# A change to a kernel

A Trainium2 kernel in Tile. Each change is traced through the code before it is run; then its result is given, and at the end why.

## The inputs

From the reference program:

~~~python
D_MODEL = 1024
BATCH = 1
SEQ = 2048
DEPTH = 2
D_MIX = D_MODEL
DN_HEADS = 4
DN_DK = 128
DN_DV = 128
DN_CONV = 4
DN_CHUNK = 64
DN_WIDTH = DN_HEADS * DN_DV
DN_KEY_WIDTH = DN_HEADS * DN_DK
GLA_HEADS = 4
GLA_DK = 64
GLA_DV = 128
GLA_GATE_RANK = 16
GLA_TAU = 16.0
GLA_CHUNK = 16
GLA_WIDTH = GLA_HEADS * GLA_DV
GLA_KEY_WIDTH = GLA_HEADS * GLA_DK
IN_SIZES = (DN_KEY_WIDTH, DN_KEY_WIDTH, DN_WIDTH,
            DN_WIDTH,
            DN_HEADS, DN_HEADS,
            GLA_KEY_WIDTH, GLA_KEY_WIDTH, GLA_WIDTH,
            GLA_WIDTH,
            GLA_GATE_RANK)
D_IN_PROJ = 3 * 512 + 512 + 4 + 4 + 256 + 256 + 512 + 512 + 16
DEEPNORM_ALPHA = (2.0 * DEPTH) ** 0.25
DEEPNORM_BETA = (8.0 * DEPTH) ** -0.25
NORM_EPS = 1e-6
kernel_name = "hymba_style_gdn_gla_deepnorm"
_drawn_inputs = setup_inputs
def setup_inputs(seed: int = 0) -> dict:
    key = jax.random.key(seed)
    ks = jax.random.split(key, 12)
    f32 = jnp.float32
    x = jax.random.normal(ks[0], (BATCH, SEQ, D_MODEL), f32)
    col_scale = jnp.concatenate([
        jnp.ones((2 * DN_KEY_WIDTH,), f32),
        jnp.full((DN_WIDTH,), DEEPNORM_BETA, f32),
        jnp.ones((DN_WIDTH + 2 * DN_HEADS + 2 * GLA_KEY_WIDTH,), f32),
        jnp.full((GLA_WIDTH,), DEEPNORM_BETA, f32),
        jnp.ones((GLA_WIDTH + GLA_GATE_RANK,), f32)])
    w_in = jax.random.normal(ks[1], (DEPTH, D_MODEL, D_IN_PROJ), f32) * (D_MODEL ** -0.5) * col_scale
    conv_w = jax.random.normal(ks[2], (DEPTH, DN_CONV, DN_KEY_WIDTH * 2 + DN_WIDTH), f32) * (DN_CONV ** -0.5)
    dn_a_log = jnp.log(jax.random.uniform(ks[3], (DEPTH, DN_HEADS), f32, 1.0, 16.0))
    dt = jnp.exp(jax.random.uniform(ks[4], (DEPTH, DN_HEADS), f32, math.log(1e-3), math.log(1e-1)))
    dn_dt_bias = dt + jnp.log(-jnp.expm1(-dt))
    gla_gate_w2 = jax.random.normal(ks[5], (DEPTH, GLA_GATE_RANK, GLA_KEY_WIDTH), f32) * (GLA_GATE_RANK ** -0.5)
    gla_gate_b = 0.1 * jax.random.normal(ks[6], (DEPTH, GLA_KEY_WIDTH), f32)
    dn_norm_g = 1.0 + 0.02 * jax.random.normal(ks[7], (DEPTH, DN_DV), f32)
    gla_norm_g = 1.0 + 0.02 * jax.random.normal(ks[8], (DEPTH, GLA_DV), f32)
    w_out = jax.random.normal(ks[9], (DEPTH, D_MIX, D_MODEL), f32) * (D_MIX ** -0.5) * DEEPNORM_BETA
    ln_g = 1.0 + 0.02 * jax.random.normal(ks[10], (DEPTH, D_MODEL), f32)
    ln_b = 0.02 * jax.random.normal(ks[11], (DEPTH, D_MODEL), f32)
    return {"x": x, "w_in": w_in, "conv_w": conv_w, "dn_a_log": dn_a_log,
            "dn_dt_bias": dn_dt_bias, "gla_gate_w2": gla_gate_w2, "gla_gate_b": gla_gate_b,
            "dn_norm_g": dn_norm_g, "gla_norm_g": gla_norm_g, "w_out": w_out,
            "ln_g": ln_g, "ln_b": ln_b}
def setup_inputs(seed=0):
    import zlib
    import numpy as np
    out = dict(_drawn_inputs(seed))
    spreads = {}
    factors = {'gla_gate_b': 5.837, 'dn_norm_g': 8.0, 'gla_norm_g': 8.0}
    for name, (base, spread) in spreads.items():
        noise = np.random.default_rng([zlib.crc32(name.encode()), seed]).standard_normal(out[name].shape)
        drawn = base * np.exp(spread * noise) if base else spread * noise
        out[name] = __import__('jax').numpy.asarray(drawn.astype(out[name].dtype))
    for name, factor in factors.items():
        out[name] = (out[name] * factor).astype(out[name].dtype)
    return out
~~~

## The kernel

This version passes the check below. Parts that the changes do not touch are left out, as marked.

~~~python
import math
from contextlib import ExitStack
from functools import partial
import concourse.bass as bass
import concourse.tile as tile
from concourse import mybir
from concourse._compat import with_exitstack
F32 = mybir.dt.float32
F32R = mybir.dt.float32r
U8 = mybir.dt.uint8
AF = mybir.ActivationFunctionType
ALU = mybir.AluOpType
AX = mybir.AxisListType
PSUM = bass.MemoryType.PSUM
DRAM = bass.MemoryType.DRAM
P = 128
D = 1024
KT = D // P
BLK = 512
NC = BLK // P
HALF = 1024
NB = HALF // BLK
NCH = HALF // P
EPS = 1e-6
TAU = 16.0
Q0, K0, V0, Z0, B0, GQ0, GK0, GV0, GZ0, GR0 = 0, 512, 1024, 1536, 2048, 2056, 2312, 2568, 3080, 3592
SLOTS = {"xt": 4, "wh": 3, "wl": 3, "wr": 2, "oT": 10, "kT": 3, "kd": 3, "dec": 2, "U": 2, "Nn": 2, "lf": 2, "g4": 4,
         "qT": 2, "vb": 2, "raw": 2, "y": 3, "o": 2, "cc": 4, "ncc": 2, "sk": 2, "rk": 4, "sqq": 2, "ssd": 2, "rsd": 2,
         "ssq": 2, "rs": 2, "edec": 2, "bst": 2, "bmv": 2, "rst": 2, "nb": 2, "U32": 2}
BANKS = {"pj": 2, "tr": 3, "ch": 2, "mg": 1}
LEVELS_BLOCK = (64, 32, 16)
LEVELS_MASK = (8, 4, 2, 1)
@with_exitstack
def hymba_trunk(ctx: ExitStack, tc, x, w_in, conv_w, dn_a_log, dn_dt_bias, gla_gate_w2, gla_gate_b,
# ... lines 35 to 40 left out
    cp = ctx.enter_context(tc.tile_pool(name="cp", bufs=1))
    sb = ctx.enter_context(tc.tile_pool(name="sb", bufs=2))
    ps = ctx.enter_context(tc.tile_pool(name="ps", bufs=2, space=PSUM))
    dr = ctx.enter_context(tc.tile_pool(name="dr", bufs=2, space=DRAM))
    uid = [0]
    def T(shape, tag, dt=F32):
        uid[0] += 1
        return sb.tile(shape, dt, tag=tag, name=f"{tag}_{uid[0]}", bufs=SLOTS.get(tag, 1))
    def PS(shape, tag):
        uid[0] += 1
        return ps.tile(shape, F32, tag=tag, name=f"{tag}_{uid[0]}", bufs=BANKS[tag])
    def C(shape, name, dt=F32):
        return cp.tile(shape, dt, tag=name, name=name)
    def small(w, tag):
        return T([P, w], tag)
    ident = C([P, P], "ident")
    tri = C([P, P], "tri")
    strict = C([P, P], "strict")
    ones = C([P, P], "ones")
# ... lines 60 to 66 left out
    mhalf = C([P, 8], "mhalf")
# ... lines 68 to 74 left out
    lmask = {}
# ... lines 76 to 89 left out
        lmask[s] = m
# ... lines 91 to 105 left out
    qpad = [C([P, NC, 2, 64], f"qpad{i}") for i in range(2)]
    for t in qpad:
        nc.gpsimd.memset(t, 0.0)
    cw = C([P, 48], "cw")
    cwh = C([P, 48], "cwh")
    gd = C([P, 1], "gd")
# ... lines 112 to 120 left out
    def bc(ap, n):
        return ap.unsqueeze(2).to_broadcast([ap.shape[0], ap.shape[1], n])
    def load_w(src, n_k, width_parts, k0=0):
        raw = T([P, n_k, sum(w for _, w in width_parts)], "wr")
        o = 0
        for c0, w in width_parts:
            nc.sync.dma_start(raw[:, :, o:o + w],
                              src[k0 * P:(k0 + n_k) * P, c0:c0 + w].rearrange("(k p) c -> p k c", p=P))
            o += w
        hi = T([P, n_k, o], "wh", F32R)
        nc.scalar.copy(hi, raw)
        lo = T([P, n_k, o], "wl", F32R)
        nc.vector.tensor_tensor(out=lo, in0=raw, in1=hi.bitcast(F32), op=ALU.subtract)
        return hi, lo
    def load_group(l, c0):
        return load_w(w_in[l], KT, [(c0, P)])
    later, anchor, tables = [], [], []
    def issue_after(ins, prev):
        tc.add_manual_dep(ins.ins, prev.ins.name,
                          mybir.DependencyInfo(mybir.DependencyClass.NoSync, mybir.DependencyReason.DATA),
                          reason="order")
    def run_later():
        while later:
            later.pop(0)()
    def proj_group(w, xtb):
        hi, lo = w
        xh, xl = xtb
        acc = PS([P, BLK], "pj")
        for k in range(KT):
            nc.tensor.matmul(acc, hi[:, k, :], xh[:, k, :], start=(k == 0), stop=False)
            nc.tensor.matmul(acc, hi[:, k, :], xl[:, k, :], start=False, stop=False)
        for k in range(KT):
            nc.tensor.matmul(acc, lo[:, k, :], xh[:, k, :], start=False, stop=(k == KT - 1))
        return acc
    def load_row(src, t):
        row = T([P, D], "g4")
        nc.sync.dma_start(row, src[t:t + P, :])
        return row
    def prep_xt(rows):
        hi = T([P, KT, BLK], "xt", F32R)
        lo = T([P, KT, BLK], "xt", F32R)
# ... lines 162 to 172 left out
    def layer_params(l):
        nc.gpsimd.memset(halo, 0.0)
        cwr = T([48, P], "Tb")
        nc.sync.dma_start(cwr, conv_w[l].rearrange("k (g p) -> (k g) p", p=P))
        pt = PS([P, 48], "tr")
        nc.tensor.transpose(pt, cwr, ident[:48, :48])
        nc.vector.tensor_copy(cw, pt)
        nc.vector.tensor_scalar(out=cwh, in0=cw, scalar1=0.5, scalar2=None, op0=ALU.mult)
        nc.sync.dma_start(gd, dn_norm_g[l].rearrange("(p o) -> p o", o=1))
        nc.sync.dma_start(gg, gla_norm_g[l].rearrange("(p o) -> p o", o=1))
        raw = T([50, 256], "Y")
        w2, bias = gla_gate_w2[l], gla_gate_b[l].rearrange("(o e) -> o e", o=1)
        for r, w in ((0, w2), (16, bias), (17, w2), (33, bias), (34, w2)):
# ... lines 186 to 194 left out
        nc.vector.tensor_scalar(out=nega, in0=nega, scalar1=-1.0, scalar2=None, op0=ALU.mult)
    def load_v(l, p, with_small, between=lambda: None):
        parts = [(GV0 + 256 * p, 256)]
        if with_small:
            parts += [(GR0, 16), (B0, 8)]
        ws = []
        for k0, n in (((0, 3), (3, 3), (6, 2)) if with_small else ((0, 4), (4, 4))):
            h, lo = load_w(w_in[l], n, parts, k0)
            between()
            ws += [(h[:, i, :], lo[:, i, :]) for i in range(n)]
        return ws
    def proj_v(ws, xtb, b, sm):
        wd = ws[0][0].shape[-1]
        v = T([P, NC, 256], "g4")
# ... lines 209 to 221 left out
    def dn_gates(sm):
        W = NCH * 4
# ... lines 224 to 234 left out
        nc.scalar.activation(e, e, AF.Exp, scale=-1.0)
# ... lines 236 to 252 left out
        grow = dr.tile([NCH, 4, P], F32, tag="gr", name=f"gr_{uid[0]}", bufs=2)
        nc.sync.dma_start(grow.rearrange("c h t -> (c h) t"), row)
        return (beta, eg), (ngc, grow)
    def dn_decay(cums, n, decd):
        ngc, grow = cums
        h, b = divmod(n, NB)
        d = T([P, NC, P], "dec")
        nc.sync.dma_start(d, grow[b * NC:(b + 1) * NC, h, :].unsqueeze(0).to_broadcast([P, NC, P]))
        nc.gpsimd.affine_select(out=d, in_=d, pattern=[[0, NC], [1, P]], base=0, channel_multiplier=-1,
                                compare_op=ALU.is_ge, fill=-1e30)
        for c in range(NC):
            i = (b * NC + c) * 4 + h
            r = nc.scalar.activation(d[:, c, :], d[:, c, :], AF.Exp, bias=ngc[:, i:i + 1])
            if n == 0 and c == 0:
                issue_after(r, anchor[-1])
        nc.sync.dma_start(decd[n].rearrange("p (c t) -> p c t", c=NC), d)
    def gla_split(sm):
        hi, lo, gr = sm[:, :, 0:16], sm[:, :, 17:33], sm[:, :, 34:50]
        nc.scalar.copy(hi.bitcast(F32R), gr)
        nc.vector.tensor_tensor(out=lo, in0=gr, in1=hi, op=ALU.subtract)
        nc.vector.tensor_copy(gr, hi)
    def gla_gates(sm, p, b):
        pt = PS([50, NC, P], "tr")
# ... lines 276 to 282 left out
        nc.scalar.activation(a, pz, AF.Abs)
        issue_after(nc.scalar.activation(a, a, AF.Exp, scale=-1.0), tables[-1])
        nc.scalar.activation(a, a, AF.Ln, bias=1.0)
        nc.vector.scalar_tensor_tensor(out=a, in0=pz, scalar=0.0, in1=a, op0=ALU.min, op1=ALU.subtract)
        B = T([P, BLK], "lf")
        for c in range(NC):
            cs = slice(c * P, (c + 1) * P)
            nc.vector.tensor_tensor_scan(out=B[:, cs], data0=ones, data1=a[:, cs], initial=0.0,
                                         op0=ALU.mult, op1=ALU.add)
        return B
    def finish_head(o, gain):
        pt = PS([P, NC, P], "ch")
        for c in range(NC):
            tc.keep_in_program_order(nc.tensor.transpose(pt[:, c, :], o[:, c, :], ident))
        oT = T([P, BLK], "oT")
        nc.scalar.activation(oT, pt.rearrange("p c t -> p (c t)"), AF.Copy, scale=gain)
        return oT
    def gla_qk(pq, pk):
        qT = T([P, BLK], "qT")
        kT = T([P, BLK], "kT")
        nc.scalar.activation(qT, pq, AF.Copy, scale=0.125)
        nc.scalar.copy(kT, pk)
        return qT, kT
    def gla_block(p, qk, B, v, S):
        it = 1.0 / TAU
        qT, kT = qk
        B3 = B.rearrange("p (c t) -> p c t", c=NC)
        QE = T([P, BLK], "vb")
        EB = T([P, BLK], "y")
        anchor.append(nc.scalar.activation(EB, B, AF.Exp, scale=it))
        nc.vector.tensor_tensor(out=QE, in0=qT, in1=EB, op=ALU.mult)
        edec = small(NC, "edec")
        nc.vector.tensor_copy(edec, EB.rearrange("p (c t) -> p c t", c=NC)[:, :, P - 1])
        A = T([P, NC, 2, P], "g4")
        nc.gpsimd.memset(A, 0.0)
        banks = [PS([P, BLK], "tr") for _ in range(2)]
        d32 = [t[:, 0:256].rearrange("p (k c i) -> p k c i", k=2, c=NC) for t in banks]
        d64 = [t[0:64, 256:512].rearrange("p (c i) -> p c i", c=NC) for t in banks]
        for c in range(NC):
            for h in range(2):
                for j in range(0, P, 32):
                    r, cs = slice(64 * h, 64 * h + 64), slice(c * P + j, c * P + j + 32)
                    nc.tensor.matmul(d32[h][j:j + 32, 0, c, :], kT[r, cs], qT[r, cs], start=True, stop=True)
        def level(s):
            n = BLK // (2 * s)
            w = T([P, 515], "raw")[:, 0:BLK]
            w3 = w.rearrange("p (n t) -> p n t", n=n)
            Bn = B.rearrange("p (n t) -> p n t", n=n)
            nc.vector.tensor_tensor(out=w3, in0=Bn, in1=Bn[:, :, s - 1:s].to_broadcast([P, n, 2 * s]),
                                    op=ALU.subtract)
            nc.scalar.activation(w3[:, :, 0:s], w3[:, :, 0:s], AF.Exp, scale=-it)
            nc.scalar.activation(w3[:, :, s:], w3[:, :, s:], AF.Exp, scale=it)
            lv = T([P, BLK], "y")
            l3 = lv.rearrange("p (n t) -> p n t", n=n)
            nc.vector.tensor_tensor(out=l3[:, :, 0:s], in0=w3[:, :, 0:s],
                                    in1=kT.rearrange("p (n t) -> p n t", n=n)[:, :, 0:s], op=ALU.mult)
            nc.vector.tensor_tensor(out=l3[:, :, s:], in0=w3[:, :, s:],
                                    in1=qT.rearrange("p (n t) -> p n t", n=n)[:, :, s:], op=ALU.mult)
            return lv
        for s in LEVELS_BLOCK:
            lv = level(s)
            for c in range(NC):
                for h in range(2):
                    r = slice(64 * h, 64 * h + 64)
                    for j in range(0, P, 2 * s):
                        dst = (d64[h][:, c, :] if s == 64 else d32[h][j:j + s, 1, c, :] if s == 32
                               else d32[h][j:j + s, 0, c, s:])
                        nc.tensor.matmul(dst, lv[r, c * P + j:c * P + j + s], lv[r, c * P + j + s:c * P + j + 2 * s],
                                         start=True, stop=True)
        run_later()
        Ad = T([P, NC, 2, 32], "Y")
        for h in range(2):
            nc.scalar.copy(A[0:64, :, h, 64:128], d64[h])
            for j in (0, 64):
                nc.scalar.copy(A[j:j + 32, :, h, j + 32:j + 64], d32[h][j:j + 32, 1])
            nc.vector.tensor_tensor(out=Ad[:, :, h, :], in0=d32[h][:, 0], in1=m0.unsqueeze(1).to_broadcast([P, NC, 32]),
                                    op=ALU.mult)
        for s in LEVELS_MASK:
            n = BLK // (2 * s)
            q3 = qT.rearrange("p (n t) -> p n t", n=n)[:, :, s:]
            Bn = B.rearrange("p (n t) -> p n t", n=n)
            w = T([P, 515], "raw")[:, 0:BLK]
            if s > 1:
                w3 = w.rearrange("p (n t) -> p n t", n=n)
                nc.vector.tensor_tensor(out=w3, in0=Bn, in1=Bn[:, :, s - 1:s].to_broadcast([P, n, 2 * s]),
                                        op=ALU.subtract)
                nc.scalar.activation(w3[:, :, 0:s], w3[:, :, 0:s], AF.Exp, scale=-it)
                nc.scalar.activation(w3[:, :, s:], w3[:, :, s:], AF.Exp, scale=it)
                e3 = w3[:, :, s:]
                nc.vector.tensor_tensor(out=w3[:, :, 0:s], in0=w3[:, :, 0:s],
                                        in1=kT.rearrange("p (n t) -> p n t", n=n)[:, :, 0:s], op=ALU.mult)
                left = w
            else:
                e3 = w[:, 0:n].unsqueeze(2)
                nc.vector.tensor_tensor(out=e3, in0=Bn[:, :, 1:2], in1=Bn[:, :, 0:1], op=ALU.subtract)
                nc.scalar.activation(e3, e3, AF.Exp, scale=it)
                left = kT
            qp = qpad[s in (8, 2)]
            for h in range(2):
                r = slice(64 * h, 64 * h + 64)
                dst = qp[r, :, h, :].rearrange("p c (n s) -> p c n s", s=s)
                c4 = lambda t: t[r].rearrange("p (c n) s -> p c n s", c=NC)
                nc.vector.tensor_tensor(out=dst, in0=c4(e3), in1=c4(q3), op=ALU.mult)
            pl = PS([P, NC, 2, 16], "tr")
            for c in range(NC):
                for j in range(0, P, 32):
                    nc.tensor.matmul(pl[j:j + 32, c, :, :], left[:, c * P + j:c * P + j + 32],
                                     qp[:, c, :, j // 2:j // 2 + 16], start=True, stop=True)
            dst = Ad.rearrange("p c h (n t) -> p (c h) n t", t=2 * s)[:, :, :, s:]
            msk = lmask[s].rearrange("p (n s) -> p n s", s=s).unsqueeze(1).to_broadcast([P, 2 * NC, 16 // s, s])
            nc.vector.copy_predicated(dst, msk, pl.rearrange("p c h (n s) -> p (c h) n s", s=s))
        for j in range(0, P, 32):
            copy = nc.vector.tensor_copy if j % 64 else nc.scalar.copy
            copy(A[j:j + 32, :, :, j:j + 32], Ad[j:j + 32])
        KE = T([P, 515], "raw")[:, 0:BLK]
        nc.vector.tensor_tensor(out=KE.rearrange("p (c t) -> p c t", c=NC),
                                in0=B3[:, :, P - 1:P].to_broadcast([P, NC, P]), in1=B3, op=ALU.subtract)
        nc.scalar.activation(KE, KE, AF.Exp, scale=it)
        nc.vector.tensor_tensor(out=KE, in0=KE, in1=kT, op=ALU.mult)
        pt = PS([P, NC, P], "tr")
        for c in range(NC):
            nc.tensor.transpose(pt[:, c, :], KE[:, c * P:(c + 1) * P], ident)
        kend = T([P, NC, P], "kd")
        nc.scalar.copy(kend, pt)
        os_ = [T([P, NC, P], "o") for _ in range(2)]
        ssq = small(2 * NC, "ssq")
        for c in range(NC):
            cs = slice(c * P, (c + 1) * P)
            pn = PS([P, P], "mg")
            for h in range(2):
                r = slice(64 * h, 64 * h + 64)
                po = PS([P, P], "ch")
                nc.tensor.matmul(po, A[:, c, h, :], v[:, c, h * P:(h + 1) * P], start=True, stop=False)
                nc.tensor.matmul(po, QE[r, cs], S[r, :], start=False, stop=True)
                nc.scalar.activation(T([P, P], "sq", mybir.dt.bfloat16), po, AF.Square, scale=P ** -0.5, accum_out=ssq[:, 2 * c + h:2 * c + h + 1])
                nc.vector.tensor_copy(os_[h][:, c, :], po)
                nc.tensor.matmul(pn[r, :], kend[:, c, r], v[:, c, h * P:(h + 1) * P], start=True, stop=True)
            nc.vector.scalar_tensor_tensor(out=S, in0=S, scalar=edec[:, c:c + 1], in1=pn, op0=ALU.mult, op1=ALU.add)
            s2 = ssq[:, 2 * c:2 * c + 2]
            nc.vector.tensor_scalar(out=s2, in0=s2, scalar1=EPS, scalar2=None, op0=ALU.add)
            nc.gpsimd.tensor_tensor(out=s2, in0=s2, in1=mhalf[:, 0:2], op=ALU.pow)
            for h in range(2):
                nc.scalar.activation(os_[h][:, c, :], os_[h][:, c, :], AF.Copy, scale=ssq[:, 2 * c + h:2 * c + h + 1])
        return [(os_[h], gg) for h in range(2)]
    def conv_silu(acc, grp, dst_tag, by_tanh=False):
        raw = T([P, 515], "raw")
        nc.gpsimd.tensor_copy(raw[:, 0:3], halo[:, grp, :])
        nc.scalar.copy(raw[:, 3:515], acc)
        nc.gpsimd.tensor_copy(halo[:, grp, :], raw[:, 512:515])
        w = cwh if by_tanh else cw
        y = T([P, BLK], "y")
        nc.scalar.activation(y, acc, AF.Copy, scale=w[:, 36 + grp:37 + grp])
        for k in (2, 1, 0):
            nc.vector.scalar_tensor_tensor(out=y, in0=raw[:, k:k + BLK], scalar=w[:, 12 * k + grp:12 * k + grp + 1],
                                           in1=y, op0=ALU.mult, op1=ALU.add)
        dst = T([P, BLK], dst_tag)
        if by_tanh:
            nc.scalar.activation(dst, y, AF.Tanh)
            nc.vector.scalar_tensor_tensor(out=dst, in0=dst, scalar=1.0, in1=y, op0=ALU.add, op1=ALU.mult)
        else:
            nc.scalar.activation(dst, y, AF.Silu)
        return dst
    def transpose4(src):
        pt = PS([P, NC, P], "tr")
        for c in range(NC):
            nc.tensor.transpose(pt[:, c, :], src[:, c * P:(c + 1) * P], ident)
        return pt
    def sumsq4(pt, dst):
        for c in range(NC):
            nc.scalar.activation(T([P, P], "sq", mybir.dt.bfloat16), pt[:, c, :], AF.Square, accum_out=dst[:, c:c + 1])
    def diag4(Nb):
        return bass.AP(Nb.tensor, Nb.offset, [Nb.ap[0], (4 * 32 + 4, 8), (32, 4), (1, 4)])
    def dn_cols(gates, h, b):
        beta, eg = gates
        hs = lambda t: t.rearrange("p (c h) -> p c h", h=4)[:, b * NC:(b + 1) * NC, h]
        return hs(beta), eg.rearrange("p f (c h) -> p f c h", h=4)[:, :, b * NC:(b + 1) * NC, h]
    def dn_keys(l, h, b, wk, xtb, gates, decd):
        beta, eg = dn_cols(gates, h, b)
        dec = T([P, NC, P], "dec")
        nc.sync.dma_start(dec, decd[h * NB + b].rearrange("p (c t) -> p c t", c=NC))
        kT = conv_silu(proj_group(wk, xtb), 4 + h, "kT", h == 0 and b == 0)
        pt = transpose4(kT)
        sk = small(NC, "sk")
        sumsq4(pt, sk)
        nc.vector.tensor_scalar(out=sk, in0=sk, scalar1=EPS, scalar2=None, op0=ALU.add)
        kd = T([P, NC, P], "kd")
        nc.vector.tensor_tensor(out=kd, in0=pt, in1=bc(eg[:, 1], P), op=ALU.mult)
# ... lines 470 to 480 left out
        Nn = T([P, NC, P], "Nn")
# ... lines 482 to 491 left out
        nd = dr.tile([NC, P, 32], F32, tag="nd", name=f"nd_{l}_{h}_{b}_{uid[0]}", bufs=3)
# ... lines 493 to 495 left out
        V = T([P, 8, 4, 4], "V")
        nc.vector.tensor_copy(V, diag4(Nb))
        nc.gpsimd.memset(V.rearrange("p n j i -> p n (j i)")[:, :, 0:16:5], 1.0)
        t8 = T([P, 8, 2], "t8")
        def axpy(dst, a, m, w):
            nc.vector.tensor_tensor(out=t8[:, :, 0:w], in0=a, in1=m, op=ALU.mult)
            nc.vector.tensor_tensor(out=dst, in0=dst, in1=t8[:, :, 0:w], op=ALU.add)
# ... lines 503 to 507 left out
        for n in range(8):
            w, t4 = 4 * n, tinit[:, :, 4 * n:4 * n + 4]
            if n:
# ... lines 511 to 513 left out
                R = T([P, 4, 4], "R")
                nc.vector.tensor_reduce(R, tmp, axis=AX.X, op=ALU.add)
                nc.vector.tensor_tensor(out=R, in0=R, in1=t4, op=ALU.add)
            else:
                R = t4
# ... lines 519 to 523 left out
        ud = dr.tile([NC, 4, 8, 4, 32], F32, tag="ud", name=f"ud_{l}_{h}_{b}_{uid[0]}", bufs=3)
# ... lines 525 to 528 left out
    def dn_merge(keys):
        kT, kd, dec, cc, rk, Nn, U32 = keys
        U = T([P, NC, P], "U")
# ... lines 532 to 535 left out
        T64 = T([64, NC, 64], "T64")
# ... lines 537 to 540 left out
        py = PS([P, NC, 32], "mg")
# ... lines 542 to 545 left out
        Y = T([P, NC, 64], "Y")[:, :, 0:32]
# ... lines 547 to 557 left out
        py = PS([P, NC, 64], "mg")
# ... lines 559 to 567 left out
    def dn_rest(h, b, wv, wq, xtb, gates, keys, S):
        kT, kd, dec, cc, rk = keys[0:5]
        _, eg = dn_cols(gates, h, b)
        pt = transpose4(conv_silu(proj_group(wv, xtb), 8 + h, "y"))
        vb = T([P, NC, P], "vb")
        nc.vector.tensor_tensor(out=vb, in0=pt, in1=bc(rk, P), op=ALU.mult)
        qT = conv_silu(proj_group(wq, xtb), h, "qT")
# ... lines 575 to 578 left out
        at = T([P, NC, P], "at")
# ... lines 580 to 584 left out
        U = dn_merge(keys)
        o = T([P, NC, P], "o")
        ssq = small(NC, "ssd")
        def scale_o(c):
            tc.keep_in_program_order(
                nc.scalar.activation(o[:, c, :], o[:, c, :], AF.Copy, scale=ssq[:, c:c + 1]))
        for c in range(NC):
# ... lines 592 to 616 left out
            s1 = ssq[:, c:c + 1]
            nc.vector.tensor_tensor(out=s1, in0=s1, in1=sq_[:, c:c + 1], op=ALU.add)
            nc.gpsimd.tensor_tensor(out=s1, in0=s1, in1=mhalf[:, 0:1], op=ALU.pow)
        scale_o(NC - 1)
        return o, gd
    def gate(w, xtb, get, by_tanh=False):
        acc = proj_group(w, xtb)
        oT = get()
        y = T([P, BLK], "y")
        if by_tanh:
            nc.scalar.activation(y, acc, AF.Tanh, scale=0.5)
            nc.vector.scalar_tensor_tensor(out=y, in0=y, scalar=1.0, in1=acc, op0=ALU.add, op1=ALU.mult)
            nc.vector.scalar_tensor_tensor(out=oT, in0=oT, scalar=0.5, in1=y, op0=ALU.mult, op1=ALU.mult)
        else:
            nc.scalar.activation(y, acc, AF.Silu)
            nc.vector.tensor_tensor(out=oT, in0=oT, in1=y, op=ALU.mult)
    def load_wo(l, n):
        hi = T([P, KT, BLK], "xt", F32R)
        lo = T([P, KT, BLK], "xt", F32R)
        for k in range(0, KT, 2):
            ks = slice(k, k + 2)
            raw = T([P, 2, BLK], "g4")
            nc.sync.dma_start(raw, w_out[l][k * P:(k + 2) * P, n * BLK:(n + 1) * BLK]
                              .rearrange("(k p) c -> p k c", p=P))
            nc.scalar.copy(hi[:, ks, :], raw)
            nc.vector.tensor_tensor(out=lo[:, ks, :], in0=raw, in1=hi[:, ks, :].bitcast(F32), op=ALU.subtract)
        return hi, lo
    def split_o(c, oTs, og):
        b, cs = c // NC, slice((c % NC) * P, (c % NC + 1) * P)
        oh = T([P, KT, P], "wh", F32R)
        ol = T([P, KT, P], "wl", F32R)
        gl = T([P, 4, P], "o")
        nc.sync.dma_start(gl, og[b][:, :, cs].rearrange("h p t -> p h t"))
        parts = [(slice(e, e + 1), oTs[e][b][:, cs].unsqueeze(1)) for e in range(4)] + [(slice(4, 8), gl)]
        for ks, src in parts:
            nc.scalar.copy(oh[:, ks, :], src)
            nc.vector.tensor_tensor(out=ol[:, ks, :], in0=src, in1=oh[:, ks, :].bitcast(F32), op=ALU.subtract)
        return oh, ol
    def out_half(o2, wo, n, y, st):
        (oh, ol), (wh, wl) = o2, wo
        acc = PS([P, BLK], "pj")
        for k in range(KT):
            nc.tensor.matmul(acc, oh[:, k, :], wh[:, k, :], start=(k == 0), stop=False)
            nc.tensor.matmul(acc, oh[:, k, :], wl[:, k, :], start=False, stop=False)
        for k in range(KT):
            nc.tensor.matmul(acc, ol[:, k, :], wh[:, k, :], start=False, stop=(k == KT - 1))
        nc.vector.scalar_tensor_tensor(out=y, in0=y, scalar=alpha, in1=acc, op0=ALU.mult, op1=ALU.add)
        nc.vector.bn_stats(st[:, n, :], y)
    def norm_rows(ys, st, lng, lnb, dst):
        mv = T([P, 2], "bmv")
        nc.vector.bn_aggr(mv, st)
        rst = small(1, "rst")
        nc.vector.tensor_scalar(out=rst, in0=mv[:, 1:2], scalar1=EPS, scalar2=None, op0=ALU.add)
        nc.gpsimd.tensor_tensor(out=rst, in0=rst, in1=mhalf[:, 0:1], op=ALU.pow)
        for n, y in enumerate(ys):
            nc.vector.scalar_tensor_tensor(out=y, in0=y, scalar=mv[:, 0:1], in1=lng[n], op0=ALU.subtract, op1=ALU.mult)
        for n, y in enumerate(ys):
            cs = slice(n * BLK, (n + 1) * BLK)
            nc.vector.scalar_tensor_tensor(out=y, in0=y, scalar=rst, in1=lnb[n], op0=ALU.mult, op1=ALU.add)
            nc.sync.dma_start(dst[:, cs], y)
    def out_proj(l, so, do, src, dst, oTs, og, wo, last):
        lng, lnb = [], []
        for dst_, src_, tag in ((lng, ln_g[l], "dec"), (lnb, ln_b[l], "Nn")):
# ... lines 680 to 697 left out
    cur = x[0]
    for l in range(depth):
        if l == depth - 1:
            nxt = out[0]
        else:
            nxt = [dr.tile([HALF, D], F32, tag=f"xs{i}", name=f"xs_{l}_{i}", bufs=1) for i in range(n_half)]
# ... lines 704 to 712 left out
        for hf in range(n_half):
            t0 = hf * HALF
            src, so = (cur, t0) if not isinstance(cur, list) else (cur[hf], 0)
            dst, do = (nxt, t0) if not isinstance(nxt, list) else (nxt[hf], 0)
            sm = T([P, NCH, 58], "sm")
            nc.gpsimd.memset(sm, 1.0)
            og = [dr.tile([4, P, BLK], F32, tag=f"og{b}", name=f"og_{l}_{hf}_{b}", bufs=2) for b in range(NB)]
            oTs = [[None] * NB for _ in range(4)]
            keys, wk = {}, {}
            def keys_of(n):
                h, b = divmod(n, NB)
                if h < 4:
                    if b == 0:
                        wk[h] = load_group(l, K0 + P * h)
                    keys[n] = dn_keys(l, h, b, wk[h], xt[b], gates, decd)
            xt, vt, lfs, qk, wqk, og_t = [], {}, {}, {}, {}, {}
            def gla_load(p, b):
                lfs[p, b] = gla_gates(sm, p, b)
                if b == 0:
                    wqk[p] = load_group(l, GQ0 + P * p), load_group(l, GK0 + P * p)
                qk[p, b] = gla_qk(*(proj_group(w, xt[b]) for w in wqk[p]))
            def gla(p, b):
                outs = gla_block(p, qk[p, b], lfs[p, b], vt[p, b], Sg[p])
                og_t[p, b] = [None, None]
                def finish(h):
                    og_t[p, b][h] = finish_head(*outs[h])
                later.extend([lambda: finish(0), lambda: finish(1)])
# ... lines 740 to 749 left out
            decd = dr.tile([4 * NB, P, BLK], F32, tag="decd", name=f"decd_{l}_{hf}", bufs=2)
# ... lines 751 to 763 left out
            gla_load(1, 1)
            for n in range(4, 4 * NB):
                dn_decay(cums, n, decd)
            keys_of(0)
            def gla_gate(e):
                w = load_group(l, GZ0 + P * e)
                for b in range(NB):
                    get = lambda: og_t[e // 2, b][e % 2]
                    gate(w, xt[b], get, e == 0)
                    nc.sync.dma_start(og[b][e], get())
            def dn_gate(hs, bs=range(NB)):
                for b in bs:
                    for h in hs:
                        if (h, "z") not in wk:
                            wk[h, "z"] = load_group(l, Z0 + P * h)
                        gate(wk[h, "z"], xt[b], lambda: oTs[h][b])
            gla_gate(0)
            gla(1, 1)
            gates_at = {0: (gla_gate, 1), 1: (gla_gate, 2), 2: (gla_gate, 3), 3: (dn_gate, [0]), 5: (dn_gate, [1])}
            def dn_finish(h, b, t):
                oTs[h][b] = finish_head(*t)
            for h in range(4):
                for b in range(NB):
# ... lines 787 to 801 left out
        cur = nxt
_INS = ["x", "w_in", "conv_w", "dn_a_log", "dn_dt_bias", "gla_gate_w2", "gla_gate_b", "dn_norm_g", "gla_norm_g",
        "w_out", "ln_g", "ln_b"]
def kernel(**inputs):
# ... lines 806 to 812 left out
    for name in _INS:
        a = _np.ascontiguousarray(inputs[name])
        arrays[f"in_{name}_dram"] = a
        args.append(nc.dram_tensor(f"in_{name}_dram", a.shape, _mybir.dt.from_np(a.dtype), kind="ExternalInput").ap())
    args.append(nc.dram_tensor("out_0_dram", inputs["x"].shape, F32, kind="ExternalOutput").ap())
# ... lines 818 to 822 left out
~~~

## The check

Each version is built for the chip and then run in the instruction-level simulator with its race detector on. The run must end, and the outputs must be finite and agree with the reference within bounds. A version can fail by a data race, a semaphore race, a deadlock, NaN or inf, wrong values, a read of memory that it has not written, or a refusal by the build. The simulator fills memory that was never written with NaN and refuses most reads of bytes that still belong to an earlier tile. Tile gives a tile its slot at its first write; tiles of one tag take their slots in the order in which the code first writes them, while other ready work may be reordered; a deadlock over slots is found when the kernel is built.

## Change 1, to the kernel above

~~~diff
--- before.py
+++ after.py
@@ -24,7 +24,7 @@
 EPS = 1e-6
 TAU = 16.0
 Q0, K0, V0, Z0, B0, GQ0, GK0, GV0, GZ0, GR0 = 0, 512, 1024, 1536, 2048, 2056, 2312, 2568, 3080, 3592
-SLOTS = {"xt": 4, "wh": 3, "wl": 3, "wr": 2, "oT": 10, "kT": 3, "kd": 3, "dec": 2, "U": 2, "Nn": 2, "lf": 2, "g4": 4,
+SLOTS = {"xt": 4, "wh": 3, "wl": 3, "wr": 2, "oT": 6, "kT": 3, "kd": 3, "dec": 2, "U": 2, "Nn": 2, "lf": 2, "g4": 4, "tt": 1, "lv": 2, "Sc": 3,
          "qT": 2, "vb": 2, "raw": 2, "y": 3, "o": 2, "cc": 4, "ncc": 2, "sk": 2, "rk": 4, "sqq": 2, "ssd": 2, "rsd": 2,
          "ssq": 2, "rs": 2, "edec": 2, "bst": 2, "bmv": 2, "rst": 2, "nb": 2, "U32": 2}
 BANKS = {"pj": 2, "tr": 3, "ch": 2, "mg": 1}
@@ -103,11 +103,10 @@
     for r in range(4):
         nc.vector.tensor_copy(tinit[:, r, :].rearrange("p (g r) -> p g r", r=4)[:, :, r], oh8)
     halo = C([P, 12, 3], "halo")
-    qpad = [C([P, NC, 2, 64], f"qpad{i}") for i in range(2)]
+    qpad = [C([P, 2, BLK], f"qpad{i}") for i in range(1)]
     for t in qpad:
         nc.gpsimd.memset(t, 0.0)
     cw = C([P, 48], "cw")
-    cwh = C([P, 48], "cwh")
     gd = C([P, 1], "gd")
     gg = C([P, 1], "gg")
     w2b = C([50, 256], "w2b", F32R)
@@ -134,7 +133,7 @@
         return hi, lo
     def load_group(l, c0):
         return load_w(w_in[l], KT, [(c0, P)])
-    later, anchor, tables = [], [], []
+    later, anchor, tables, silus = [], [], [], []
     def issue_after(ins, prev):
         tc.add_manual_dep(ins.ins, prev.ins.name,
                           mybir.DependencyInfo(mybir.DependencyClass.NoSync, mybir.DependencyReason.DATA),
@@ -177,7 +176,6 @@
         pt = PS([P, 48], "tr")
         nc.tensor.transpose(pt, cwr, ident[:48, :48])
         nc.vector.tensor_copy(cw, pt)
-        nc.vector.tensor_scalar(out=cwh, in0=cw, scalar1=0.5, scalar2=None, op0=ALU.mult)
         nc.sync.dma_start(gd, dn_norm_g[l].rearrange("(p o) -> p o", o=1))
         nc.sync.dma_start(gg, gla_norm_g[l].rearrange("(p o) -> p o", o=1))
         raw = T([50, 256], "Y")
@@ -263,8 +261,8 @@
         for c in range(NC):
             i = (b * NC + c) * 4 + h
             r = nc.scalar.activation(d[:, c, :], d[:, c, :], AF.Exp, bias=ngc[:, i:i + 1])
-            if n == 0 and c == 0:
-                issue_after(r, anchor[-1])
+            issue_after(r, anchor[-1])
+            anchor[-1] = r
         nc.sync.dma_start(decd[n].rearrange("p (c t) -> p c t", c=NC), d)
     def gla_split(sm):
         hi, lo, gr = sm[:, :, 0:16], sm[:, :, 17:33], sm[:, :, 34:50]
@@ -284,12 +282,19 @@
         issue_after(nc.scalar.activation(a, a, AF.Exp, scale=-1.0), tables[-1])
         nc.scalar.activation(a, a, AF.Ln, bias=1.0)
         nc.vector.scalar_tensor_tensor(out=a, in0=pz, scalar=0.0, in1=a, op0=ALU.min, op1=ALU.subtract)
-        B = T([P, BLK], "lf")
-        for c in range(NC):
-            cs = slice(c * P, (c + 1) * P)
-            nc.vector.tensor_tensor_scan(out=B[:, cs], data0=ones, data1=a[:, cs], initial=0.0,
-                                         op0=ALU.mult, op1=ALU.add)
-        return B
+        f = T([P, BLK], "lf")
+        anchor.append(nc.scalar.activation(f, a, AF.Exp, scale=1.0 / TAU))
+        return f
+    def span_decays(f):
+        t = T([P, BLK], "tt")
+        spans, o, prev = {1: f}, 0, f
+        for s in (2, 4, 8, 16, 32, 64, 128):
+            n = BLK // s
+            cur = t[:, o:o + n]
+            p2 = prev.rearrange("p (n t) -> p n t", t=2)
+            nc.gpsimd.tensor_tensor(out=cur, in0=p2[:, :, 0], in1=p2[:, :, 1], op=ALU.mult)
+            spans[s], o, prev = cur, o + n, cur
+        return spans
     def finish_head(o, gain):
         pt = PS([P, NC, P], "ch")
         for c in range(NC):
@@ -303,144 +308,125 @@
         nc.scalar.activation(qT, pq, AF.Copy, scale=0.125)
         nc.scalar.copy(kT, pk)
         return qT, kT
-    def gla_block(p, qk, B, v, S):
-        it = 1.0 / TAU
+    def gla_block(p, qk, f, v, S):
         qT, kT = qk
-        B3 = B.rearrange("p (c t) -> p c t", c=NC)
-        QE = T([P, BLK], "vb")
-        EB = T([P, BLK], "y")
-        anchor.append(nc.scalar.activation(EB, B, AF.Exp, scale=it))
-        nc.vector.tensor_tensor(out=QE, in0=qT, in1=EB, op=ALU.mult)
-        edec = small(NC, "edec")
-        nc.vector.tensor_copy(edec, EB.rearrange("p (c t) -> p c t", c=NC)[:, :, P - 1])
+        spans = span_decays(f)
+        edec = spans[P]
+        def double(k, q, s, kd, qd):
+            n = BLK // (2 * s)
+            sp = spans[s].rearrange("p (n t) -> p n t", t=2)
+            c = lambda t: t.rearrange("p (n t) -> p n t", n=n)
+            nc.vector.tensor_tensor(out=c(kd)[:, :, 0:s], in0=c(k)[:, :, 0:s],
+                                    in1=sp[:, :, 1:2].to_broadcast([P, n, s]), op=ALU.mult)
+            nc.scalar.copy(c(kd)[:, :, s:], c(k)[:, :, s:])
+            for r, d in qd:
+                nc.vector.tensor_tensor(out=c(d)[:, :, s:], in0=c(q)[r, :, s:],
+                                        in1=sp[r, :, 0:1].to_broadcast([r.stop - r.start, n, s]), op=ALU.mult)
+                nc.scalar.copy(c(d)[:, :, 0:s], c(q)[r, :, 0:s])
+        qs = T([P, BLK], "y")
+        nc.vector.tensor_tensor(out=qs, in0=qT, in1=f, op=ALU.mult)
+        lv = {1: (kT, qs)}
+        tags = {2: "y", 4: "Nn", 8: "U", 16: "raw", 32: "vb", 64: "lv"}
+        for s in (1, 2, 4, 8, 16, 32):
+            t = tags[2 * s]
+            kn, qn = (T([P, 515], t)[:, 0:BLK] for _ in range(2))  if t == "raw" else (T([P, BLK], t) for _ in range(2))
+            double(*lv[s], s, kn, [(slice(0, P), qn)])
+            lv[2 * s] = kn, qn
+        KE = T([P, BLK], "at")
+        QE = qpad[0]
+        double(*lv[64], 64, KE, [(slice(64 * h, 64 * h + 64), QE[64 * h:64 * h + 64, h, :]) for h in range(2)])
+        pt = PS([P, NC, P], "tr")
+        for c in range(NC):
+            first = nc.tensor.transpose(pt[:, c, :], KE[:, c * P:(c + 1) * P], ident)
+        kend = T([P, NC, P], "kd")
+        nc.scalar.copy(kend, pt)
         A = T([P, NC, 2, P], "g4")
         nc.gpsimd.memset(A, 0.0)
         banks = [PS([P, BLK], "tr") for _ in range(2)]
+        pl = PS([P, 4, NC, 2, 16], "tr")
         d32 = [t[:, 0:256].rearrange("p (k c i) -> p k c i", k=2, c=NC) for t in banks]
         d64 = [t[0:64, 256:512].rearrange("p (c i) -> p c i", c=NC) for t in banks]
-        for c in range(NC):
-            for h in range(2):
-                for j in range(0, P, 32):
-                    r, cs = slice(64 * h, 64 * h + 64), slice(c * P + j, c * P + j + 32)
-                    nc.tensor.matmul(d32[h][j:j + 32, 0, c, :], kT[r, cs], qT[r, cs], start=True, stop=True)
-        def level(s):
-            n = BLK // (2 * s)
-            w = T([P, 515], "raw")[:, 0:BLK]
-            w3 = w.rearrange("p (n t) -> p n t", n=n)
-            Bn = B.rearrange("p (n t) -> p n t", n=n)
-            nc.vector.tensor_tensor(out=w3, in0=Bn, in1=Bn[:, :, s - 1:s].to_broadcast([P, n, 2 * s]),
-                                    op=ALU.subtract)
-            nc.scalar.activation(w3[:, :, 0:s], w3[:, :, 0:s], AF.Exp, scale=-it)
-            nc.scalar.activation(w3[:, :, s:], w3[:, :, s:], AF.Exp, scale=it)
-            lv = T([P, BLK], "y")
-            l3 = lv.rearrange("p (n t) -> p n t", n=n)
-            nc.vector.tensor_tensor(out=l3[:, :, 0:s], in0=w3[:, :, 0:s],
-                                    in1=kT.rearrange("p (n t) -> p n t", n=n)[:, :, 0:s], op=ALU.mult)
-            nc.vector.tensor_tensor(out=l3[:, :, s:], in0=w3[:, :, s:],
-                                    in1=qT.rearrange("p (n t) -> p n t", n=n)[:, :, s:], op=ALU.mult)
-            return lv
+        rows = [slice(64 * h, 64 * h + 64) for h in range(2)]
+        pn = PS([P, NC, P], "mg")
+        chain = [None]
+        def small_mm(*a):
+            m = nc.tensor.matmul(*a, start=True, stop=True)
+            if chain[0] is not None:
+                issue_after(m, chain[0])
+            chain[0] = m
+        for c in range(NC):
+            for h, r in enumerate(rows):
+                small_mm(pn[r, c, :], kend[:, c, r], v[:, c, h * P:(h + 1) * P])
         for s in LEVELS_BLOCK:
-            lv = level(s)
+            kl, ql = lv[s]
             for c in range(NC):
-                for h in range(2):
-                    r = slice(64 * h, 64 * h + 64)
-                    for j in range(0, P, 2 * s):
+                for j in range(0, P, 2 * s):
+                    for h, r in enumerate(rows):
+                        o = c * P + j
                         dst = (d64[h][:, c, :] if s == 64 else d32[h][j:j + s, 1, c, :] if s == 32
                                else d32[h][j:j + s, 0, c, s:])
-                        nc.tensor.matmul(dst, lv[r, c * P + j:c * P + j + s], lv[r, c * P + j + s:c * P + j + 2 * s],
-                                         start=True, stop=True)
+                        if s == 16:
+                            small_mm(d32[h][j:j + 32, 0, c, :], kT[r, o:o + 32], qT[r, o:o + 32])
+                        small_mm(dst, kl[r, o:o + s], ql[r, o + s:o + 2 * s])
+        for m, s in enumerate(LEVELS_MASK):
+            kl, ql = lv[s]
+            for c in range(NC):
+                for j in range(0, P, 32):
+                    for h, r in enumerate(rows):
+                        o = c * P + j
+                        qh = ql[r, o:o + 32].rearrange("p (n t) -> p n t", t=2 * s)[:, :, s:]
+                        small_mm(pl[j:j + 32, m, c, h, :].rearrange("p (n t) -> p n t", t=s), kl[r, o:o + 32], qh)
         run_later()
+        Sall = [S] + [T([P, P], "Sc") for _ in range(NC - 1)]
         Ad = T([P, NC, 2, 32], "Y")
+        for c in range(NC - 1):
+            nc.vector.scalar_tensor_tensor(out=Sall[c + 1], in0=Sall[c], scalar=edec[:, c:c + 1], in1=pn[:, c, :],
+                                           op0=ALU.mult, op1=ALU.add)
         for h in range(2):
             nc.scalar.copy(A[0:64, :, h, 64:128], d64[h])
             for j in (0, 64):
                 nc.scalar.copy(A[j:j + 32, :, h, j + 32:j + 64], d32[h][j:j + 32, 1])
             nc.vector.tensor_tensor(out=Ad[:, :, h, :], in0=d32[h][:, 0], in1=m0.unsqueeze(1).to_broadcast([P, NC, 32]),
                                     op=ALU.mult)
-        for s in LEVELS_MASK:
-            n = BLK // (2 * s)
-            q3 = qT.rearrange("p (n t) -> p n t", n=n)[:, :, s:]
-            Bn = B.rearrange("p (n t) -> p n t", n=n)
-            w = T([P, 515], "raw")[:, 0:BLK]
-            if s > 1:
-                w3 = w.rearrange("p (n t) -> p n t", n=n)
-                nc.vector.tensor_tensor(out=w3, in0=Bn, in1=Bn[:, :, s - 1:s].to_broadcast([P, n, 2 * s]),
-                                        op=ALU.subtract)
-                nc.scalar.activation(w3[:, :, 0:s], w3[:, :, 0:s], AF.Exp, scale=-it)
-                nc.scalar.activation(w3[:, :, s:], w3[:, :, s:], AF.Exp, scale=it)
-                e3 = w3[:, :, s:]
-                nc.vector.tensor_tensor(out=w3[:, :, 0:s], in0=w3[:, :, 0:s],
-                                        in1=kT.rearrange("p (n t) -> p n t", n=n)[:, :, 0:s], op=ALU.mult)
-                left = w
-            else:
-                e3 = w[:, 0:n].unsqueeze(2)
-                nc.vector.tensor_tensor(out=e3, in0=Bn[:, :, 1:2], in1=Bn[:, :, 0:1], op=ALU.subtract)
-                nc.scalar.activation(e3, e3, AF.Exp, scale=it)
-                left = kT
-            qp = qpad[s in (8, 2)]
-            for h in range(2):
-                r = slice(64 * h, 64 * h + 64)
-                dst = qp[r, :, h, :].rearrange("p c (n s) -> p c n s", s=s)
-                c4 = lambda t: t[r].rearrange("p (c n) s -> p c n s", c=NC)
-                nc.vector.tensor_tensor(out=dst, in0=c4(e3), in1=c4(q3), op=ALU.mult)
-            pl = PS([P, NC, 2, 16], "tr")
-            for c in range(NC):
-                for j in range(0, P, 32):
-                    nc.tensor.matmul(pl[j:j + 32, c, :, :], left[:, c * P + j:c * P + j + 32],
-                                     qp[:, c, :, j // 2:j // 2 + 16], start=True, stop=True)
+        for m, s in enumerate(LEVELS_MASK):
             dst = Ad.rearrange("p c h (n t) -> p (c h) n t", t=2 * s)[:, :, :, s:]
             msk = lmask[s].rearrange("p (n s) -> p n s", s=s).unsqueeze(1).to_broadcast([P, 2 * NC, 16 // s, s])
-            nc.vector.copy_predicated(dst, msk, pl.rearrange("p c h (n s) -> p (c h) n s", s=s))
+            nc.vector.copy_predicated(dst, msk, pl[:, m].rearrange("p c h (n s) -> p (c h) n s", s=s))
         for j in range(0, P, 32):
             copy = nc.vector.tensor_copy if j % 64 else nc.scalar.copy
             copy(A[j:j + 32, :, :, j:j + 32], Ad[j:j + 32])
-        KE = T([P, 515], "raw")[:, 0:BLK]
-        nc.vector.tensor_tensor(out=KE.rearrange("p (c t) -> p c t", c=NC),
-                                in0=B3[:, :, P - 1:P].to_broadcast([P, NC, P]), in1=B3, op=ALU.subtract)
-        nc.scalar.activation(KE, KE, AF.Exp, scale=it)
-        nc.vector.tensor_tensor(out=KE, in0=KE, in1=kT, op=ALU.mult)
-        pt = PS([P, NC, P], "tr")
-        for c in range(NC):
-            nc.tensor.transpose(pt[:, c, :], KE[:, c * P:(c + 1) * P], ident)
-        kend = T([P, NC, P], "kd")
-        nc.scalar.copy(kend, pt)
+        ssq = small(2 * NC, "ssq")
+        po = [PS([P, 2, 2, P], "ch") for _ in range(2)]
+        for c in range(NC):
+            for h in range(2):
+                d = po[c // 2][:, c % 2, h, :]
+                nc.tensor.matmul(d, A[:, c, h, :], v[:, c, h * P:(h + 1) * P], start=True, stop=False)
+                nc.tensor.matmul(d, QE[:, h, c * P:(c + 1) * P], Sall[c], start=False, stop=True)
+                nc.scalar.activation(T([P, P], "sq", mybir.dt.bfloat16), d, AF.Square, scale=P ** -0.5,
+                                     accum_out=ssq[:, 2 * c + h:2 * c + h + 1])
+        nc.vector.scalar_tensor_tensor(out=S, in0=Sall[NC - 1], scalar=edec[:, NC - 1:NC], in1=pn[:, NC - 1, :],
+                                       op0=ALU.mult, op1=ALU.add)
+        nc.vector.tensor_scalar(out=ssq, in0=ssq, scalar1=EPS, scalar2=None, op0=ALU.add)
+        nc.gpsimd.tensor_tensor(out=ssq, in0=ssq, in1=mhalf, op=ALU.pow)
         os_ = [T([P, NC, P], "o") for _ in range(2)]
-        ssq = small(2 * NC, "ssq")
-        for c in range(NC):
-            cs = slice(c * P, (c + 1) * P)
-            pn = PS([P, P], "mg")
+        for c in range(NC):
             for h in range(2):
-                r = slice(64 * h, 64 * h + 64)
-                po = PS([P, P], "ch")
-                nc.tensor.matmul(po, A[:, c, h, :], v[:, c, h * P:(h + 1) * P], start=True, stop=False)
-                nc.tensor.matmul(po, QE[r, cs], S[r, :], start=False, stop=True)
-                nc.scalar.activation(T([P, P], "sq", mybir.dt.bfloat16), po, AF.Square, scale=P ** -0.5, accum_out=ssq[:, 2 * c + h:2 * c + h + 1])
-                nc.vector.tensor_copy(os_[h][:, c, :], po)
-                nc.tensor.matmul(pn[r, :], kend[:, c, r], v[:, c, h * P:(h + 1) * P], start=True, stop=True)
-            nc.vector.scalar_tensor_tensor(out=S, in0=S, scalar=edec[:, c:c + 1], in1=pn, op0=ALU.mult, op1=ALU.add)
-            s2 = ssq[:, 2 * c:2 * c + 2]
-            nc.vector.tensor_scalar(out=s2, in0=s2, scalar1=EPS, scalar2=None, op0=ALU.add)
-            nc.gpsimd.tensor_tensor(out=s2, in0=s2, in1=mhalf[:, 0:2], op=ALU.pow)
-            for h in range(2):
-                nc.scalar.activation(os_[h][:, c, :], os_[h][:, c, :], AF.Copy, scale=ssq[:, 2 * c + h:2 * c + h + 1])
+                nc.scalar.activation(os_[h][:, c, :], po[c // 2][:, c % 2, h, :], AF.Copy,
+                                     scale=ssq[:, 2 * c + h:2 * c + h + 1])
         return [(os_[h], gg) for h in range(2)]
-    def conv_silu(acc, grp, dst_tag, by_tanh=False):
+    def conv_silu(acc, grp, dst_tag):
         raw = T([P, 515], "raw")
         nc.gpsimd.tensor_copy(raw[:, 0:3], halo[:, grp, :])
         nc.scalar.copy(raw[:, 3:515], acc)
         nc.gpsimd.tensor_copy(halo[:, grp, :], raw[:, 512:515])
-        w = cwh if by_tanh else cw
+        w = cw
         y = T([P, BLK], "y")
         nc.scalar.activation(y, acc, AF.Copy, scale=w[:, 36 + grp:37 + grp])
         for k in (2, 1, 0):
             nc.vector.scalar_tensor_tensor(out=y, in0=raw[:, k:k + BLK], scalar=w[:, 12 * k + grp:12 * k + grp + 1],
                                            in1=y, op0=ALU.mult, op1=ALU.add)
         dst = T([P, BLK], dst_tag)
-        if by_tanh:
-            nc.scalar.activation(dst, y, AF.Tanh)
-            nc.vector.scalar_tensor_tensor(out=dst, in0=dst, scalar=1.0, in1=y, op0=ALU.add, op1=ALU.mult)
-        else:
-            nc.scalar.activation(dst, y, AF.Silu)
+        issue_after(nc.scalar.activation(dst, y, AF.Silu), silus[-1])
         return dst
     def transpose4(src):
         pt = PS([P, NC, P], "tr")
@@ -460,7 +446,7 @@
         beta, eg = dn_cols(gates, h, b)
         dec = T([P, NC, P], "dec")
         nc.sync.dma_start(dec, decd[h * NB + b].rearrange("p (c t) -> p c t", c=NC))
-        kT = conv_silu(proj_group(wk, xtb), 4 + h, "kT", h == 0 and b == 0)
+        kT = conv_silu(proj_group(wk, xtb), 4 + h, "kT")
         pt = transpose4(kT)
         sk = small(NC, "sk")
         sumsq4(pt, sk)
@@ -619,17 +605,12 @@
             nc.gpsimd.tensor_tensor(out=s1, in0=s1, in1=mhalf[:, 0:1], op=ALU.pow)
         scale_o(NC - 1)
         return o, gd
-    def gate(w, xtb, get, by_tanh=False):
+    def gate(w, xtb, get):
         acc = proj_group(w, xtb)
         oT = get()
         y = T([P, BLK], "y")
-        if by_tanh:
-            nc.scalar.activation(y, acc, AF.Tanh, scale=0.5)
-            nc.vector.scalar_tensor_tensor(out=y, in0=y, scalar=1.0, in1=acc, op0=ALU.add, op1=ALU.mult)
-            nc.vector.scalar_tensor_tensor(out=oT, in0=oT, scalar=0.5, in1=y, op0=ALU.mult, op1=ALU.mult)
-        else:
-            nc.scalar.activation(y, acc, AF.Silu)
-            nc.vector.tensor_tensor(out=oT, in0=oT, in1=y, op=ALU.mult)
+        issue_after(nc.scalar.activation(y, acc, AF.Silu), silus[-1])
+        nc.vector.tensor_tensor(out=oT, in0=oT, in1=y, op=ALU.mult)
     def load_wo(l, n):
         hi = T([P, KT, BLK], "xt", F32R)
         lo = T([P, KT, BLK], "xt", F32R)
@@ -645,9 +626,10 @@
         b, cs = c // NC, slice((c % NC) * P, (c % NC + 1) * P)
         oh = T([P, KT, P], "wh", F32R)
         ol = T([P, KT, P], "wl", F32R)
-        gl = T([P, 4, P], "o")
+        gl = T([P, 6, P], "g4")
         nc.sync.dma_start(gl, og[b][:, :, cs].rearrange("h p t -> p h t"))
-        parts = [(slice(e, e + 1), oTs[e][b][:, cs].unsqueeze(1)) for e in range(4)] + [(slice(4, 8), gl)]
+        parts = [(slice(0, 2), gl[:, 0:2]), (slice(4, 8), gl[:, 2:6])]
+        parts += [(slice(e, e + 1), oTs[e][b][:, cs].unsqueeze(1)) for e in (2, 3)]
         for ks, src in parts:
             nc.scalar.copy(oh[:, ks, :], src)
             nc.vector.tensor_tensor(out=ol[:, ks, :], in0=src, in1=oh[:, ks, :].bitcast(F32), op=ALU.subtract)
@@ -716,7 +698,7 @@
             dst, do = (nxt, t0) if not isinstance(nxt, list) else (nxt[hf], 0)
             sm = T([P, NCH, 58], "sm")
             nc.gpsimd.memset(sm, 1.0)
-            og = [dr.tile([4, P, BLK], F32, tag=f"og{b}", name=f"og_{l}_{hf}_{b}", bufs=2) for b in range(NB)]
+            og = [dr.tile([6, P, BLK], F32, tag=f"og{b}", name=f"og_{l}_{hf}_{b}", bufs=2) for b in range(NB)]
             oTs = [[None] * NB for _ in range(4)]
             keys, wk = {}, {}
             def keys_of(n):
@@ -764,22 +746,27 @@
             gla_load(1, 1)
             for n in range(4, 4 * NB):
                 dn_decay(cums, n, decd)
+            silus.append(nc.scalar.preload_act_table_set("silu_and_others"))
+            issue_after(silus[-1], anchor[-1])
             keys_of(0)
             def gla_gate(e):
                 w = load_group(l, GZ0 + P * e)
                 for b in range(NB):
                     get = lambda: og_t[e // 2, b][e % 2]
-                    gate(w, xt[b], get, e == 0)
-                    nc.sync.dma_start(og[b][e], get())
+                    gate(w, xt[b], get)
+                    nc.sync.dma_start(og[b][2 + e], get())
             def dn_gate(hs, bs=range(NB)):
                 for b in bs:
                     for h in hs:
                         if (h, "z") not in wk:
                             wk[h, "z"] = load_group(l, Z0 + P * h)
                         gate(wk[h, "z"], xt[b], lambda: oTs[h][b])
+                        if h < 2:
+                            nc.sync.dma_start(og[b][h], oTs[h][b])
             gla_gate(0)
+            gla_gate(1)
             gla(1, 1)
-            gates_at = {0: (gla_gate, 1), 1: (gla_gate, 2), 2: (gla_gate, 3), 3: (dn_gate, [0]), 5: (dn_gate, [1])}
+            gates_at = {1: (gla_gate, 2), 2: (gla_gate, 3), 3: (dn_gate, [0]), 5: (dn_gate, [1])}
             def dn_finish(h, b, t):
                 oTs[h][b] = finish_head(*t)
             for h in range(4):
~~~

### Trace

1. The hunks in order.
 - `SLOTS`: `oT` 10 to 6, new `tt` 1, `lv` 2, `Sc` 3. `Nn` 2, `U` 2, `y` 3, `raw` 2, `vb` 2 stay.
 - `qpad`: one constant `[P, 2, BLK]` instead of two `[P, NC, 2, 64]`; `cwh` and its writer go.
 - `dn_decay`: every Exp is ordered behind `anchor[-1]`.
 - `gla_gates`: returns per-token decays `f` (tag `lf`) instead of prefix sums.
 - `span_decays`: new, tag `tt`, products on gpsimd.
 - `gla_block`: doubling levels in tags `y`, `Nn`, `U`, `raw`, `vb`, `lv`; `KE` in `at`; `QE` in `qpad[0]`; one `pl`, one `pn`, two `po` banks; state copies in `Sc`.
 - `conv_silu`, `gate`: the Tanh form goes; Silu is ordered behind `silus[-1]`.
 - `split_o`, `og`: six rows per block, `gl` moves from `o` to `g4`.
 - Main loop: a Silu table preload, `gla_gate(1)` moved before `gla(1, 1)`, two DN heads stored to `og`.

2. Space. `qpad` stays at 4096 bytes per partition. `tt` adds 2048, `lv` 4096, `Sc` 3 x 512 = 1536, together 7680. `oT` gives back 4 x 2048 = 8192 and `cwh` 192 more. Among the printed sizes the total falls, so space closes.

3. Arithmetic of the spans. `t` receives 256, 128, 64, 32, 16, 8 and 4 columns, 508 of 512. `edec = spans[P]` is `[P, 4]`, one column per chunk. In `double`, a left-half key is multiplied by the whole right span and a right-half query by the whole left span. At s = 1, `qs = qT*f` carries the query's own decay, so key i against query j gets the product over i+1..j. At s = 64, `KE` carries decay to the chunk end and `QE` decay from its start. All factors are at most 1, so no overflow arises. Both inputs of the gpsimd product are in SBUF, which that engine may read. The values are right.

4. `QE` and the state. `qpad[0][64h:64h+64, h, :]` is fully written by `double` (left by copy, right by product), and the other half holds the memset zeros. The K = 128 product with `Sall[c]` therefore picks head h. Three `Sc` tiles fit three slots. The final write of `S` comes after `Sall[0]` is read by chunk 0's matmul; Tile tracks that read-then-write. This closes.

5. PSUM slots. Tag `tr` has 3 banks: `pt`, two `banks`, then `pl`, which takes `pt`'s bank once `kend` is copied. `kend` needs only `pt`, so no cycle. `pn` is 4 x 128 fp32 = 2048 bytes, one bank; `po` is 2 x 2 x 128 fp32, one bank each, and `ch` has two. In `po` one group finishes before the next `start=True`, so a bit clear harms no open sum.

6. Row tiles into `pl`. `small_mm(pl[j:j + 32, m, c, h, :]..., kl[r, o:o + 32], qh)` alternates h = 0 (rows 0-63) and h = 1 (rows 64-127), both into partitions j..j+31 of one bank. The Trainium skill's PSUM page says two TensorE writes from different row tiles into one bank and quadrant may collide, and queue order does not keep them apart. The removed form used zero-padded K = 128 operands here. `issue_after` adds only a NoSync edge, which is order of issue. This is a possible bank conflict, met only when the program runs.

7. Level tiles live together. Every pair in `lv` is read by the `small_mm` loops, which start after `kend`, that is after all doublings. For one block the live set is: `y` 3 (`qs`, `kn`, `qn` at 2), `Nn` 2 (at 4), `U` 2 (at 8), `raw` 2, `vb` 2, `lv` 2. Each equals its slot count exactly, so a block runs only if no other tile holds a slot of these tags meanwhile. Who else holds one across a `gla_block`?

8. `keys_of(0)` is printed before `gla_gate(0)`, `gla_gate(1)` and `gla(1, 1)`. `dn_keys` does `Nn = T([P, NC, P], "Nn")`, and `dn_merge` unpacks `kT, kd, dec, cc, rk, Nn, U32 = keys`. The returned tuple line and the merge's readers are left out, but the printed unpacking carries an `Nn` from `dn_keys` into the merge. `dn_merge` is called in `dn_rest`, whose calls are in the head loop after `gla(1, 1)`. So head 0's `Nn` is held through `gla(1, 1)`.

9. Run `gla(1, 1)` by hand on tag `Nn`, two slots. First write order: head 0's `Nn`, then `kn` at span 4, then `qn` at span 4.
 - Slot 0: head 0's `Nn`, freed after its last access in `dn_merge(keys[0])`.
 - Slot 1: `kn`, once the earlier block's pair is freed. It is read by the doubling at s = 4 and by the mask matmul `kl, ql = lv[4]`.
 - `qn` needs a third slot.
 Does `kn` free first? Its mask matmul is behind `chain[0]` and the `kend` matmuls, which need `KE`. `KE` comes only from the key side, but the s = 64 matmuls in the chain use `ql` of `lv[64]`, built from `qn` at span 4. So `kn` cannot free before `qn` is written.

10. Can head 0's `Nn` free first by reordering? `dn_merge` takes `U = T([P, NC, P], "U")`, whose first write comes after the block's `kn`, `qn` of span 8 on tag `U`. The span-8 `qn` is made by `double` from the span-4 `qn`. The merge's `U` thus waits behind `qn`; `dn_rest` also takes `vb`, behind the block's span-32 pair, and `at`, behind `KE`. The `o` that follows needs `U`. Head 0's `Nn` could free ahead of `U` only if all its readers ran before; `py = PS(..., "mg")` in the merge also queues behind `pn` on the single `mg` bank, and `pn` frees only after the final `S` update, which needs `po`, hence `A`, hence the chained matmuls. A reader of `Nn` feeding or following `py` is therefore blocked too. The cycle is: `qn` waits for `Nn`, `Nn` for the merge, the merge for `mg` and `U`, those for `qn`.

11. Earlier blocks: the calls in the left-out main-loop lines before `gla_load(1, 1)` precede `keys_of(0)`, so no such `Nn` of this half need be held there. The fault is at the last block of the half.

12. Remaining places. `oT` at 6: four tiles of p = 0 are consumed by the two early gates before `gla(1, 1)`; the head loop is partly left out, so the rest is not counted. `og` rows: DN 0,1 at rows 0,1, GLA e at 2+e; `parts` maps 0:2 to `gl[:, 0:2]` and 4:8 to `gl[:, 2:6]`, and heads 2,3 come from `oTs`. The map matches. `ssq` and `mhalf` are both `[P, 8]`. `silus` is appended before the first `conv_silu`.

13. Weighing. The `pl` conflict is possible and comes at run time. The `Nn` shortage is three live tiles for two slots, does not depend on timing, and is met when the build assigns slots. It rests on the merge really reading the `Nn` it unpacks. The forecast is a deadlock over slots found at build.

Verdict before the run: it deadlocks (chance of passing: 10 in 100).

### Result

The version deadlocked.

~~~text
DeadlockException: Deadlock detected!
Tile T64_552_3653 (needed by I-3654, InstMemset from kernel.py::523) is waiting for a slot of tag 'T64' of pool 'sb' (bufs=1); all of that tag's slots are held by T64_443_3242.
Tile Sg0_2654_14141 (needed by I-14142, InstMemset from kernel.py::689) is waiting for a slot of tag 'Sg0' of pool 'sb' (bufs=1); all of that tag's slots are held by Sg0_5_145.
Tile Sg1_2655_14143 (needed by I-14144, InstMemset from kernel.py::689) is waiting for a slot of tag 'Sg1' of pool 'sb' (bufs=1); all of that tag's slots are held by Sg1_6_147.
Tile Sd0_2656_14145 (needed by I-14146, InstMemset from kernel.py::693) is waiting for a slot of tag 'Sd0' of pool 'sb' (bufs=1); all of that tag's slots are held by Sd0_7_149.
Tile Sd1_2657_14147 (needed by I-14148, InstMemset from kernel.py::693) is waiting for a slot of tag 'Sd1' of pool 'sb' (bufs=1); all of that tag's slots are held by Sd1_8_151.
Tile Sd2_2658_14149 (needed by I-14150, InstMemset from kernel.py::693) is waiting for a slot of tag 'Sd2' of pool 'sb' (bufs=1); all of that tag's slots are held by Sd2_9_153.
Tile Sd3_2659_14151 (needed by I-14152, InstMemset from kernel.py::693) is waiting for a slot of tag 'Sd3' of pool 'sb' (bufs=1); all of that tag's slots are held by Sd3_10_155.
Tile sm_2660_14153 (needed by I-14154, InstMemset from kernel.py::700) is waiting for a slot of tag 'sm' of pool 'sb' (bufs=1); all of that tag's slots are held by sm_1334_7160.
Tile dec_487_3394 (needed by I-3395, InstDMACopy from kernel.py::448) is waiting for a slot of tag 'dec' of pool 'sb' (bufs=2); all of that tag's slots are held by dec_270_2313, dec_372_2971.
Tile Nn_334_2613 (needed by I-2617, InstTensorCopy from kernel.py::325) is waiting for a slot of tag 'Nn' of pool 'sb' (bufs=2); all of that tag's slots are held by Nn_286_2380, Nn_333_2612.
[cut]
~~~

## Why change 1 failed

Another version passed the same check. Against the failing version (the hunks that bear on the fault; 3 others are left out):

~~~diff
--- before.py
+++ after.py
@@ -748,7 +749,6 @@
                 dn_decay(cums, n, decd)
             silus.append(nc.scalar.preload_act_table_set("silu_and_others"))
             issue_after(silus[-1], anchor[-1])
-            keys_of(0)
             def gla_gate(e):
                 w = load_group(l, GZ0 + P * e)
                 for b in range(NB):
@@ -766,6 +766,7 @@
             gla_gate(0)
             gla_gate(1)
             gla(1, 1)
+            keys_of(0)
             gates_at = {1: (gla_gate, 2), 2: (gla_gate, 3), 3: (dn_gate, [0]), 5: (dn_gate, [1])}
             def dn_finish(h, b, t):
                 oTs[h][b] = finish_head(*t)
~~~

Head 0's key tile and the last GLA block share tag `Nn`, which has two slots. `keys_of(0)` is called before `gla(1, 1)`, and `dn_keys` writes `Nn = T([P, NC, P], "Nn")`. `dn_merge` unpacks that tile later, in the head loop.

The change adds `tags = {2: "y", 4: "Nn", ...}`, so the block takes a pair of `Nn` tiles at span 4. The message shows it: `Nn_334_2613` waits, with `Nn_286_2380` (likely head 0's tile, by its number) and `Nn_333_2612` (likely `kn`) in the slots. `kn` frees only after its mask matmul, which the chain puts behind the span-64 matmuls; those need `qn`. Head 0's `Nn` frees only in the merge. The merge's `U` is first written after the block's span-8 pair, made from `qn`, and its `py` shares the one `mg` bank with `pn`.

The rule, first-write order within a tag, is given with the check; the message names the held slots. The other waits listed are likely consequences.

The earlier passing kernel had the same call order, but its `gla_block` took no `Nn` tile. The repair moves `keys_of(0)` below `gla(1, 1)`, so the block's pair comes first. That cures the cycle.

On a chip. The build stops while the instructions are being ordered, so no program exists and nothing reaches a chip.

The trace in hindsight. The forecast was right, and by the real cause. Steps 8 to 10 decided it: three live `Nn` tiles, two slots, `kn` unable to free before `qn`. The message confirms that exact count. Step 7 says too much in "after all doublings": `kend` needs only the key side of them, as step 9 has it, and the query side is what stalls; the outcome is the same. The sums hold: 7680 bytes added, 8192 plus 192 returned, 508 span columns.

Steps 8 and 10 rested on left-out readers of `Nn` in `dn_merge`; the held `Nn_286_2380` supports them. Step 11 rested on left-out calls and is not proved, though the block's printed pair, one tile holding a slot and one waiting, is numbered after `Nn_286_2380`.

Step 6's second fault, both heads' row tiles writing one `pl` bank, was not run. The printed hunks of the passing version do not touch `pl`, so they do not show whether that version keeps it.

To carry over. When a block begins to borrow a tag that another routine uses, list every tile of that tag still awaiting a reader across the call, and count it with the block's own live tiles against the slots.
